# Earlier start of the mixer phase: reworked operand splits, staged attention reloads and residual prefetch at the end of the attention loop

A Trainium2 kernel in raw Bass, reviewed for correctness before it was run.

## The reference

~~~python
import jax, jax.numpy as jnp
from jax import lax
import numpy as np
D_MODEL = 1024
BATCH = 1
SEQ = 1024
DEPTH = 1
N_HEADS = 8
HEAD_DIM = 64
N_KV_HEADS = 2
GROUP = N_HEADS // N_KV_HEADS
ATTN_WIDTH = N_HEADS * HEAD_DIM
KV_WIDTH = 2 * N_KV_HEADS * HEAD_DIM
N_NSA_BRANCHES = 3
CMP_BLOCK = 32
CMP_STRIDE = 16
CMP_HIDDEN = 64
SEL_BLOCK = 64
SEL_TOP_N = 16
WINDOW = 512
Q_BLOCK = 128
POOL_GROUPS = 4
POOL_GROUP_DIM = 128
POOL_WIDTH = POOL_GROUPS * POOL_GROUP_DIM
POOL_WINDOWS = (2, 4, 8, 16)
N_MIXERS = 2
D_FF = 4 * D_MODEL
IN_WIDTH = ATTN_WIDTH + N_NSA_BRANCHES * KV_WIDTH + N_NSA_BRANCHES * N_HEADS + POOL_WIDTH + N_MIXERS * D_MODEL
EPS = 1e-6
NEG = -1e30
FORCE = 1e6
kernel_name = "nsa_pool_gated_hybrid"
def rmsnorm(x, g):
    xf = x.astype(jnp.float32)
    y = xf * lax.rsqrt(jnp.mean(xf * xf, axis=-1, keepdims=True) + EPS)
    return (y * g.astype(jnp.float32)).astype(x.dtype)
def alibi_slopes():
    s = np.array([2.0 ** (-8.0 * (h + 1) / N_HEADS) for h in range(N_HEADS)], dtype=np.float32)
    return jnp.asarray(s.reshape(N_KV_HEADS, GROUP))
def compress_kv(kv, pe, w1, w2):
    S = kv.shape[1]
    n_cmp = (S - CMP_BLOCK) // CMP_STRIDE + 1
    idx = jnp.arange(n_cmp)[:, None] * CMP_STRIDE + jnp.arange(CMP_BLOCK)[None, :]
    blocks = kv[:, idx] + pe[None, None, :, None, :]
    h = jax.nn.gelu(jnp.einsum('bclgd,ldh->bcgh', blocks, w1))
    return jnp.einsum('bcgh,he->bcge', h, w2)
def nsa_attention(q, k_cmp, v_cmp, k_slc, v_slc, k_win, v_win, gates):
    B, S = q.shape[0], q.shape[1]
    nb = S // Q_BLOCK
    n_sel = S // SEL_BLOCK
    top_n = min(SEL_TOP_N, n_sel)
    n_cmp = k_cmp.shape[1]
    slopes = alibi_slopes()
    scale = HEAD_DIM ** -0.5
    cmp_start = jnp.arange(n_cmp) * CMP_STRIDE
    cmp_end = cmp_start + CMP_BLOCK - 1
    sel_start = jnp.arange(n_sel) * SEL_BLOCK
    sel_end = sel_start + SEL_BLOCK - 1
    overlap = ((cmp_start[:, None] <= sel_end[None, :]) &
               (cmp_end[:, None] >= sel_start[None, :])).astype(jnp.float32)
    k_blocks = k_slc.reshape(B, n_sel, SEL_BLOCK, N_KV_HEADS, HEAD_DIM).transpose(0, 3, 1, 2, 4)
    v_blocks = v_slc.reshape(B, n_sel, SEL_BLOCK, N_KV_HEADS, HEAD_DIM).transpose(0, 3, 1, 2, 4)
    k_pad = jnp.pad(k_win, ((0, 0), (WINDOW, 0), (0, 0), (0, 0)))
    v_pad = jnp.pad(v_win, ((0, 0), (WINDOW, 0), (0, 0), (0, 0)))
    bi = jnp.arange(B)[:, None, None, None]
    gi = jnp.arange(N_KV_HEADS)[None, :, None, None]
    j = jnp.arange(n_sel)
    q_blocks = q.reshape(B, nb, Q_BLOCK, N_KV_HEADS, GROUP, HEAD_DIM).transpose(1, 0, 2, 3, 4, 5)
    g_blocks = gates.reshape(B, nb, Q_BLOCK, N_KV_HEADS, GROUP, N_NSA_BRANCHES).transpose(1, 0, 2, 3, 4, 5)
    def one_block(args):
        i, q_blk, g_blk = args
        q0 = i * Q_BLOCK
        t = q0 + jnp.arange(Q_BLOCK)
        qs = q_blk * scale
        dist_c = (t[:, None] - cmp_end[None, :]).astype(jnp.float32)
        mask_c = dist_c >= 0
        s_c = jnp.einsum('bqgrd,bcgd->bgrqc', qs, k_cmp).astype(jnp.float32)
        s_c = s_c - slopes[None, :, :, None, None] * dist_c
        p_c = jax.nn.softmax(jnp.where(mask_c, s_c, NEG), axis=-1) * mask_c
        o_c = jnp.einsum('bgrqc,bcgd->bqgrd', p_c.astype(v_cmp.dtype), v_cmp)
        imp = jnp.einsum('bgrqc,cj->bgqj', p_c, overlap)
        cur = t // SEL_BLOCK
        future = j[None, :] > cur[:, None]
        forced = (j[None, :] == 0) | (j[None, :] == cur[:, None]) | (j[None, :] == cur[:, None] - 1)
        imp = jnp.where(future, NEG, jnp.where(forced, FORCE, imp))
        top_val, top_idx = lax.top_k(imp, top_n)
        valid = top_val > NEG / 2
        k_g = k_blocks[bi, gi, top_idx]
        v_g = v_blocks[bi, gi, top_idx]
        pos_s = top_idx[..., None] * SEL_BLOCK + jnp.arange(SEL_BLOCK)
        dist_s = (t[None, None, :, None, None] - pos_s).astype(jnp.float32)
        mask_s = valid[..., None] & (dist_s >= 0)
        s_s = jnp.einsum('bqgrd,bgqnld->bgrqnl', qs, k_g).astype(jnp.float32)
        s_s = s_s - slopes[None, :, :, None, None, None] * dist_s[:, :, None]
        s_s = jnp.where(mask_s[:, :, None], s_s, NEG).reshape(B, N_KV_HEADS, GROUP, Q_BLOCK, top_n * SEL_BLOCK)
        p_s = jax.nn.softmax(s_s, axis=-1).reshape(B, N_KV_HEADS, GROUP, Q_BLOCK, top_n, SEL_BLOCK)
        o_s = jnp.einsum('bgrqnl,bgqnld->bqgrd', p_s.astype(v_g.dtype), v_g)
        k_w = lax.dynamic_slice_in_dim(k_pad, q0, WINDOW + Q_BLOCK, axis=1)
        v_w = lax.dynamic_slice_in_dim(v_pad, q0, WINDOW + Q_BLOCK, axis=1)
        pos_w = q0 - WINDOW + jnp.arange(WINDOW + Q_BLOCK)
        dist_wi = t[:, None] - pos_w[None, :]
        mask_w = (dist_wi >= 0) & (dist_wi < WINDOW) & (pos_w >= 0)[None, :]
        s_w = jnp.einsum('bqgrd,bkgd->bgrqk', qs, k_w).astype(jnp.float32)
        s_w = s_w - slopes[None, :, :, None, None] * dist_wi.astype(jnp.float32)
        p_w = jax.nn.softmax(jnp.where(mask_w, s_w, NEG), axis=-1)
        o_w = jnp.einsum('bgrqk,bkgd->bqgrd', p_w.astype(v_w.dtype), v_w)
        o = g_blk[..., 0:1] * o_c + g_blk[..., 1:2] * o_s + g_blk[..., 2:3] * o_w
        return o.reshape(B, Q_BLOCK, ATTN_WIDTH)
    out = lax.map(one_block, (jnp.arange(nb), q_blocks, g_blocks))
    return out.transpose(1, 0, 2, 3).reshape(B, S, ATTN_WIDTH)
def pool_mixer(u, w_pool, pool_scale):
    B, S, _ = u.shape
    uf = u.astype(jnp.float32)
    c = jnp.pad(jnp.cumsum(uf, axis=1), ((0, 0), (1, 0), (0, 0)))
    t = jnp.arange(S)
    outs = []
    for gidx, w in enumerate(POOL_WINDOWS):
        sl = slice(gidx * POOL_GROUP_DIM, (gidx + 1) * POOL_GROUP_DIM)
        lo = jnp.maximum(t + 1 - w, 0)
        cnt = (t + 1 - lo).astype(jnp.float32)
        mean = (c[:, 1:, sl] - c[:, lo, sl]) / cnt[None, :, None]
        outs.append(mean - uf[..., sl])
    p = jnp.stack(outs, axis=2).astype(u.dtype)
    y = jnp.einsum('bsgc,gcd->bsgd', p, w_pool).reshape(B, S, POOL_WIDTH)
    return y * pool_scale
def setup_inputs(seed: int = 0) -> dict:
    key = jax.random.key(seed)
    ks = jax.random.split(key, 16)
    def nrm(k, shape, fan_in):
        return jax.random.normal(k, shape, jnp.float32) * (fan_in ** -0.5)
    def gain(k, shape):
        return 1.0 + 0.02 * jax.random.normal(k, shape, jnp.float32)
    return {
        "x": jax.random.normal(ks[0], (BATCH, SEQ, D_MODEL), jnp.float32),
        "norm1_g": gain(ks[1], (DEPTH, D_MODEL)),
        "w_in": nrm(ks[2], (DEPTH, D_MODEL, IN_WIDTH), D_MODEL),
        "cmp_pe": 0.02 * jax.random.normal(ks[3], (DEPTH, 2, CMP_BLOCK, HEAD_DIM), jnp.float32),
        "cmp_w1": nrm(ks[4], (DEPTH, 2, CMP_BLOCK, HEAD_DIM, CMP_HIDDEN), CMP_BLOCK * HEAD_DIM),
        "cmp_w2": nrm(ks[5], (DEPTH, 2, CMP_HIDDEN, HEAD_DIM), CMP_HIDDEN),
        "w_attn_proj": nrm(ks[6], (DEPTH, ATTN_WIDTH, D_MODEL), ATTN_WIDTH),
        "w_pool": nrm(ks[7], (DEPTH, POOL_GROUPS, POOL_GROUP_DIM, POOL_GROUP_DIM), POOL_GROUP_DIM),
        "pool_scale": gain(ks[8], (DEPTH, POOL_WIDTH)),
        "w_pool_proj": nrm(ks[9], (DEPTH, POOL_WIDTH, D_MODEL), POOL_WIDTH),
        "w_out": nrm(ks[10], (DEPTH, D_MODEL, D_MODEL), D_MODEL),
        "norm2_g": gain(ks[11], (DEPTH, D_MODEL)),
        "w_ff1": nrm(ks[12], (DEPTH, D_MODEL, D_FF), D_MODEL),
        "w_ff2": nrm(ks[13], (DEPTH, D_FF, D_MODEL), D_FF),
        "final_g": gain(ks[14], (D_MODEL,)),
    }
def reference(x, norm1_g, w_in, cmp_pe, cmp_w1, cmp_w2, w_attn_proj, w_pool, pool_scale,
              w_pool_proj, w_out, norm2_g, w_ff1, w_ff2, final_g):
    B, S, _ = x.shape
    hk = N_KV_HEADS * HEAD_DIM
    o_q = 0
    o_kv = o_q + ATTN_WIDTH
    o_gate = o_kv + N_NSA_BRANCHES * KV_WIDTH
    o_pool = o_gate + N_NSA_BRANCHES * N_HEADS
    o_merge = o_pool + POOL_WIDTH
    for l in range(DEPTH):
        h = rmsnorm(x, norm1_g[l])
        proj = h @ w_in[l]
        q = proj[..., o_q:o_kv].reshape(B, S, N_KV_HEADS, GROUP, HEAD_DIM)
        kvs = [proj[..., o_kv + bidx * KV_WIDTH: o_kv + (bidx + 1) * KV_WIDTH] for bidx in range(N_NSA_BRANCHES)]
        k_c = kvs[0][..., :hk].reshape(B, S, N_KV_HEADS, HEAD_DIM)
        v_c = kvs[0][..., hk:].reshape(B, S, N_KV_HEADS, HEAD_DIM)
        k_s = kvs[1][..., :hk].reshape(B, S, N_KV_HEADS, HEAD_DIM)
        v_s = kvs[1][..., hk:].reshape(B, S, N_KV_HEADS, HEAD_DIM)
        k_w = kvs[2][..., :hk].reshape(B, S, N_KV_HEADS, HEAD_DIM)
        v_w = kvs[2][..., hk:].reshape(B, S, N_KV_HEADS, HEAD_DIM)
        nsa_gates = jax.nn.sigmoid(proj[..., o_gate:o_pool]).reshape(B, S, N_KV_HEADS, GROUP, N_NSA_BRANCHES)
        u_pool = proj[..., o_pool:o_merge]
        merge = jax.nn.sigmoid(proj[..., o_merge:]).reshape(B, S, N_MIXERS, D_MODEL)
        k_cmp = compress_kv(k_c, cmp_pe[l, 0], cmp_w1[l, 0], cmp_w2[l, 0])
        v_cmp = compress_kv(v_c, cmp_pe[l, 1], cmp_w1[l, 1], cmp_w2[l, 1])
        a = nsa_attention(q, k_cmp, v_cmp, k_s, v_s, k_w, v_w, nsa_gates) @ w_attn_proj[l]
        b = pool_mixer(u_pool, w_pool[l], pool_scale[l]) @ w_pool_proj[l]
        x = x + (merge[..., 0, :] * a + merge[..., 1, :] * b) @ w_out[l]
        h = rmsnorm(x, norm2_g[l])
        x = x + jnp.square(jax.nn.relu(h @ w_ff1[l])) @ w_ff2[l]
    return rmsnorm(x, final_g)
_drawn_inputs = setup_inputs
def setup_inputs(seed=0):
    import zlib
    import numpy as np
    out = dict(_drawn_inputs(seed))
    spreads = {}
    factors = {'norm1_g': 4.742,
     'cmp_pe': 200.0,
     'pool_scale': 18.338,
     'norm2_g': 13.312,
     'final_g': 23.653}
    for name, (base, spread) in spreads.items():
        noise = np.random.default_rng([zlib.crc32(name.encode()), seed]).standard_normal(out[name].shape)
        drawn = base * np.exp(spread * noise) if base else spread * noise
        out[name] = __import__('jax').numpy.asarray(drawn.astype(out[name].dtype))
    for name, factor in factors.items():
        out[name] = (out[name] * factor).astype(out[name].dtype)
    return out
~~~

## The kernel before

This version passed the check below.

Parts that the change does not touch are left out, as marked.

~~~python
import concourse.bass as bass
from concourse import mybir
from contextlib import ExitStack
def hybrid_trunk(nc, x, norm1_g, w_in, cmp_pe, cmp_w1, cmp_w2, w_attn_proj, w_pool, pool_scale,
                 w_pool_proj, w_out, norm2_g, w_ff1, w_ff2, final_g, out):
    f32 = mybir.dt.float32
    f32r = mybir.dt.float32r
    ALU = mybir.AluOpType
    ACT = mybir.ActivationFunctionType
    P = 128
    S, D = x.shape[1], x.shape[2]
    KT = D // P
    TT = S // P
    HALF = 512
    FF = w_ff1.shape[2]
    HEADS, HD, GROUPS = 8, 64, 2
    GR = HEADS // GROUPS
    WIN_TILES = 512 // P
    NCMP, CSTRIDE, CBLOCK = 63, 16, 32
    CP = 64
    CP_STEP = 128 // CSTRIDE
    NEG = -1e30
    EPS = 1e-6
    O_GATE = HEADS * HD + 3 * 2 * GROUPS * HD
    O_POOL = O_GATE + 3 * HEADS
    O_MERGE = O_POOL + 512
    NG = 3 * HEADS
    GW = 32 + NG
    PAD = 16
    U_POOL, U_GATE, U_KC, U_VC, U_KS, U_VS, U_KW, U_VW, U_Q = 0, 4, 5, 6, 7, 8, 9, 10, 11
    N1 = 15
    NZ = N1
# ... lines 33 to 35 left out
    HK = KT // 2
    PAIRS = FF // (2 * P)
    RP = 2
    ROUNDS = PAIRS // RP
    I_B11, I_B21, I_T2, I_T1, I_T3, I_B22, I_T4, N_PROD = 0, 1, 2, 3, 4, 5, 6, 7
    QUADS = KT // 4
    SETS = RP + QUADS
    ITEMS = SETS * N_PROD
    DONE_ROUND = RP * N_PROD + QUADS * 2 * N_PROD
    COPIES = 3 * RP + 8 * QUADS
    SUMS = 3 * RP + 6 * QUADS
    HALVES = 2 * KT
    FIN_STEP = KT + 1
    M_BIAS, M_KHID, M_VHID, M_CMP, M_POOL, M_VS, M_GATE, M_VW, N_MISC = 2, 3, 5, 6, 14, 15, 17, 18, 19
    GELU_C = 0.7978845608028654
# ... lines 51 to 57 left out
    with ctx:
        def sem(name):
            return ctx.enter_context(nc.semaphore(name))
        START = (nc.sbuf_base + 63) // 64 * 64
        END = nc.sbuf_usable_end
        cursor = [START]
        def size_of(shape):
            n = 4
            for d in shape[1:]:
# ... lines 67 to 94 left out
        ARENA = cursor[0]
        assert ARENA % 4096 == 0
        kS = place("kS", [P, GROUPS, S], f32r)
        kW = place("kW", [P, GROUPS, S], f32r)
        vS = place("vS", [P, TT, GROUPS, 2 * HD], f32r)
        vW = place("vW", [P, TT, GROUPS, 2 * HD], f32r)
        T1 = place("T1", [P, S])
        TW = place("TW", [P, (WIN_TILES + 1) * P])
        REGION = cursor[0]
        ORDER = [7, 1, 6, 2, 5, 3, 4, 0]
        ITER = [(g, i) for g in range(GROUPS) for i in ORDER]
        NIT = len(ITER)
        def n_slc(i):
            return (i + 1) * P
        def n_win(i):
            return min(i + 1, WIN_TILES + 1) * P
        def n_row(i):
            return n_slc(i) + n_win(i) + 2 * CP
        def blocks(i):
            return [("slc", kb) for kb in range(i + 1)] + \
                   [("win", kb) for kb in range(i + 1 - n_win(i) // P, i + 1)] + [("cmp", 0)]
        PB = [place("prob0", [P, GR, n_row(7)])]
        ostg = place("ostg", [HD, 2, GR * P])
        vC = place("vC", [P, GROUPS, 2 * HD], f32r)
        QUERIES = cursor[0]
# ... lines 120 to 122 left out
        STAGE = cursor[0]
# ... lines 124 to 128 left out
        GATE_STAGE = cursor[0]
        zst = place("zst", [P, 2, HALF])
        TC = place("TC", [P, CP_STEP * (TT - 1) + CP])
# ... lines 132 to 171 left out
        olo = place("olo", [P, 4, S], f32r)
        ylo = place("ylo", [P, 4, S], f32r)
        RAW = cursor[0]
        xT = place("xT", [P, KT, S])
        TAIL = cursor[0]
        xr = place("xr", [P, 2, D])
        mg = place("mg", [P, 2, 2, HALF])
        mt = place("mt", [P, 2, HALF])
        ct = place("ct", [P, 2, HALF])
        cursor[0] = max(RAW, QUERIES - size_of([P, 2, S]))
        oraw = [None, place("oraw1", [P, 2, S])]
        oraw[0] = place("oraw0", [P, 2, S])
        assert QUERIES <= cursor[0] - size_of([P, 2, S]) and cursor[0] <= TAIL
        def at(name, shape, offset, dt=f32):
            assert offset + size_of(shape) <= END + 24, name
            return nc.alloc_sbuf_tensor_at(name, shape, dt, offset=offset)
        TILE = HALF * 4
        WRAW, WHI, WLO, AHI, ALO = 4096, 4096 + 8192, 4096 + 16384, 4096 + 24576, 4096 + 24576 + 32768
        assert ALO + 32768 == ARENA and TAIL + 14 * TILE + 8192 - TILE <= END
        free_tiles = [ARENA + TILE * c for c in range(32)] + [TAIL + TILE * c for c in range(14)]
        dead_h0 = [base + 16384 + 4096 * c for base in (AHI, ALO) for c in range(4)]
        dead_h1 = [o + TILE for o in dead_h0]
        ops, raws = {}, {}
        for part in range(2):
            for j in range(HK):
                for name in ("A11", "A12", "A22", "S1", "S2", "S3", "S4"):
# ... lines 198 to 224 left out
        RING = 4
# ... lines 226 to 238 left out
        psU = ctx.enter_context(nc.psum_tensor("psU", [P, 4, HALF], f32))
        psX = ctx.enter_context(nc.psum_tensor("psX", [P, 4, HALF], f32))
        psS0 = psU[:, 0:2, :].rearrange("p b n -> p (b n)")
        psS1 = psU[:, 2:4, :].rearrange("p b n -> p (b n)")
        proj = nc.dram_tensor("proj_scratch", [N1 * P, S], f32).ap()
        oscr = nc.dram_tensor("attn_scratch", [HEADS * HD, S], f32).ap()
        zscr = nc.dram_tensor("gate_scratch", [2 * D, S], f32).ap()
        resid = nc.dram_tensor("residual_scratch", [D, S], f32).ap()
# ... lines 247 to 266 left out
        half_b, gelu_arg, gelu_tanh = sem("half_b"), sem("gelu_arg"), sem("gelu_tanh")
        k_ready = sem("k_ready")
        q_in = [sem("q_in0"), sem("q_in1")]
        q_hi, q_lo = sem("q_hi"), sem("q_lo")
        s_slc, s_win, m_slc, m_win = sem("s_slc"), sem("s_win"), sem("m_slc"), sem("m_win")
        nb_ready, exp_done, p_ready = sem("nb_ready"), sem("exp_done"), sem("p_ready")
        t_done, pt_hi, pt_lo, pv_done = sem("t_done"), sem("pt_hi"), sem("pt_lo"), sem("pv_done")
        o_half, o_ready = sem("o_half"), sem("o_ready")
        st_o = [sem("st_o0"), sem("st_o1")]
        o_in, yo_hi, yo_lo, z_ready = [sem("o_in0"), sem("o_in1")], sem("yo_hi"), sem("yo_lo"), sem("z_ready")
        mg_in = [sem("mg_in0"), sem("mg_in1")]
        ab_read, c_sum = sem("ab_read"), sem("c_sum")
        xr_in = [sem("xr_in0"), sem("xr_in1")]
        xr_t, xT_a, xT_v, c_hi, c_lo = sem("xr_t"), sem("xT_a"), sem("xT_v"), sem("c_hi"), sem("c_lo")
        res = [sem("res0"), sem("res1")]
        pre_ready, op_raw, op_hi, op_lo = sem("pre_ready"), sem("op_raw"), sem("op_hi"), sem("op_lo")
        up_in, dn_in = [sem(f"up_in{c}") for c in range(4)], [sem(f"dn_in{c}") for c in range(4)]
        t_ready, copied, summed = sem("t_ready"), sem("copied"), sem("summed")
        sq_ready = sem("sq_ready")
# ... lines 286 to 291 left out
        st_out = [sem("st_out0"), sem("st_out1")]
        def raw_need(n):
            twice = [c for c in range(N3, N4 + 1) if c <= n and c % 2 == n % 2]
            return 16 * (n // 2 + 1) + 16 * len(twice)
# ... lines 296 to 305 left out
        Z_STEPS = 2 * KT - 2
# ... lines 307 to 339 left out
        N_LAST = item(ROUNDS - 1, RP * N_PROD)
# ... lines 341 to 350 left out
        SUM_AT = {1: 0, 4: 1, 5: 2, 6: 3}
        SUM_TILE = (0, 2, 1, 3)
        HID_AT = {I_T2: 0, I_T3: 1, I_B22: 2, I_T4: 3}
        HID_NAME = ("A11", "A22", "A12", "S1")
        HID_LO = ("A11", "A22", "A12", "S2", "S1", "S3", "S4")
# ... lines 356 to 361 left out
        HI_ORDER = [(name, j) for j in range(HK) for name in ("A11", "S3")] + \
                   [(name, j) for j in range(HK) for name in ("A12", "A22", "S1", "S2", "S4")]
        LO_ORDER = [(name, j) for j in range(HK) for name in ("A11", "S3")] + \
                   [(name, j) for j in range(HK) for name in ("A12", "S2", "S1", "S4", "A22")]
        RAW_ORDER = [("S3", j) for j in range(HK)] + [(name, j) for j in range(HK) for name in ("S1", "S2", "S4")]
        PRODUCTS = (("A11", "X"), ("A12", "Z"), ("S2", "X"), ("S1", "Y"), ("S3", "X"), ("S4", "Y"), ("A22", "X"))
# ... lines 368 to 381 left out
        def _(sp):
# ... lines 383 to 410 left out
            def load_parts(n, slot, low, high):
                sp.wait_ge(w_hi, n - 1)
                sp.wait_ge(w_lo, n - 1)
                sp.dma_start(wraw[:, slot, 0:4], low).then_inc(w_raw[slot], 16)
                sp.dma_start(wraw[:, slot, 4:8], high).then_inc(w_raw[slot], 16)
# ... lines 416 to 471 left out
            def store_z(q, h):
                sp.wait_ge(z_ready, 2 * q + h + 1)
                sp.dma_start(zscr[q * P:(q + 1) * P, h * HALF:(h + 1) * HALF], zst[:, h]).then_inc(st_z[h], 16)
            def store_o(it):
                g, i = ITER[it]
                sp.wait_ge(o_ready, it + 1)
                dst = oscr[g * GR * HD:(g + 1) * GR * HD, i * P:(i + 1) * P].rearrange("(r d) t -> d r t", d=HD)
                sp.dma_start(dst, ostg[:, it % 2].rearrange("d (r t) -> d r t", r=GR)).then_inc(st_o[it % 2], 16)
            for s in range(2):
                sp.wait_ge(st_proj[s], 16 * ((N1 + 1 - s) // 2))
# ... lines 482 to 484 left out
                if 1 <= it <= Z_STEPS:
                    store_z(it, 1)
                if it >= 1:
                    store_o(it - 1)
                if it + 2 < NIT:
                    load_q(it + 2)
                if it < Z_STEPS:
                    load_unit(NZ + it + 4)
                    store_z(it + 1, 0)
            def load_o(g):
                for s in range(2):
                    sp.wait_ge(st_o[s], 16 * (NIT // GROUPS // 2) * (g + 1))
                sp.dma_start(oraw[g][:], oscr[g * 2 * P:(g + 1) * 2 * P, :].rearrange("(k p) t -> p k t", p=P)).then_inc(o_in[g], 16)
            zscr_m = zscr.rearrange("(m z p) t -> m p z t", z=2, p=P)
            def load_gates(m, peeled):
                for h in range(2):
                    if not peeled:
                        sp.wait_ge(ab_read, 2 * m + h - 1)
                    sp.dma_start(mg[:, h], zscr_m[bass.ds(m, 1), :, :, h * HALF:(h + 1) * HALF]
                                 .rearrange("a p z t -> p (a z) t")).then_inc(mg_in[h], 16)
            def load_x(t, peeled, slot):
                if not peeled:
                    sp.wait_ge(xr_t, t - 1)
                sp.dma_start(xr[:, slot], x[0, bass.ds(P * t, P), :]).then_inc(xr_in[slot], 16)
            sp.wait_ge(s_win, GR * NIT)
            load_o(0)
            sp.wait_ge(pv_done, first_block[NIT])
            load_x(0, True, 0)
            load_x(1, True, 1)
            store_o(NIT - 1)
            load_o(1)
            load_ab(N3 + 2, N3 % 2, 2)
            sp.wait_ge(yo_lo, 2)
            load_gates(0, True)
            for h in range(2):
                store_z(2 * KT - 1, h)
            load_x(2, False, 0)
            load_ab(N3 + 3, (N3 + 1) % 2, 3)
            load_gates(1, False)
            with sp.Fori(1, KT // 2 - 1) as j:
                for u in range(2):
                    load_x(2 * j + u + 1, False, (u + 1) % 2)
# ... lines 527 to 535 left out
            def store_res(m):
                for h in range(2):
                    cols = slice(h * HALF, (h + 1) * HALF)
                    sp.wait_ge(res[h], m + 1)
                    sp.dma_start(resid[m * P:(m + 1) * P, cols], xT[:, m, cols]).then_inc(st_res, 16)
            for m in range(2, KT):
                load(N4 + m, w_out_u[:, :, m * P:(m + 1) * P], (N4 + m) % 2)
# ... lines 543 to 554 left out
            def load_down(m, split):
                sp.wait_ge(w_lo, split)
                sp.dma_start(raw_dn[m % 4][:], w_ff2_u[:, HK * (ROUNDS - 1):HK * ROUNDS, m * P:(m + 1) * P]).then_inc(dn_in[m % 4], 16)
            N_SETS = SETS * (ROUNDS - 1) + RP
            for c in range(4):
                sp.wait_ge(w_lo, N5 - 1 + c // 2)
                load_set(0, c)
            for m in range(KT - 2, KT):
                store_res(m)
            for n in range(1, N_SETS):
                past = N5 + N_PROD * (n - 1)
                sp.wait_ge(w_lo, past + I_T1 + 1)
                load_set(n, 0)
                sp.wait_ge(t_ready, 4 * n)
                load_set(n, 2)
                sp.wait_ge(w_lo, past + I_T3 + 1)
                load_set(n, 1)
                sp.wait_ge(w_lo, past + I_B22 + 1)
                load_set(n, 3)
            for m in range(KT):
# ... lines 575 to 582 left out
            for i in range(HALVES):
                m, cols = i % KT, slice(i // KT * HALF, (i // KT + 1) * HALF)
                if i >= 4:
                    sp.wait_ge(ld_res[i % 4], 16 * (i // 4))
                sp.dma_start(xF[:, m, cols], resid[m * P:(m + 1) * P, cols]).then_inc(ld_res[i % 4], 16)
                if i == 7:
                    sp.dma_start(gfb[:], final_g.partition_broadcast(P)).then_inc(gf_in, 16)
# ... lines 590 to 673 left out
        def _(act):
# ... lines 675 to 717 left out
            h_high(7)
            def evac_proj(n, slot, col, reuse=None):
                act.wait_ge(u_done, 2 * n + 1)
                if reuse is not None:
                    act.wait_ge(st_proj[slot], reuse)
                nc.scalar.activation(stage[:, slot, 0:HALF], psU[:, proj_bank(n, 0)], ACT.Copy, scale=qscale[:, col]).then_inc(ev[0], 1)
            act.wait_ge(consts, 2)
            act.wait_ge(xs_ready, TT)
            def late_half_of_bias():
                act.wait_ge(misc, M_BIAS)
                nc.scalar.activation(cbh[:], psX[HD:P, (M_BIAS - 1) % 4, 0:4], ACT.Copy).then_inc(half_b, 1)
            def late_half_of(b):
                s = (M_KHID, M_VHID)[b]
                act.wait_ge(misc, s)
                nc.scalar.activation(cz[:], psX[HD:P, (s - 1) % 4, 0:P], ACT.Copy).then_inc(half_b, 1)
            def gelu_tanh_of(b):
                act.wait_ge(gelu_arg, b + 1)
                nc.scalar.activation(cz[:, 0:GROUPS * NCMP], cv[:, 0:GROUPS * NCMP], ACT.Tanh, scale=GELU_C).then_inc(gelu_tanh, 1)
            def value_hi(s, vt, q):
                act.wait_ge(misc, s)
                ps = psX[:, (s - 1) % 4].rearrange("p (t g d) -> p t g d", t=4, g=GROUPS)
                nc.scalar.activation(vt[:, 4 * q:4 * q + 4, :, 0:HD], ps, ACT.Copy).then_inc(v_hi, 1)
            def key_hi(dst, src, s):
                act.wait_ge(s, 32)
                nc.scalar.activation(dst[:], src[:], ACT.Copy).then_inc(k_hi, 1)
            def query_hi(it):
                act.wait_ge(q_in[it % 2], 32 * (it // 2 + 1))
                if it >= 2:
                    act.wait_ge(s_win, GR * (it - 1))
                nc.scalar.activation(qh[:, it % 2], qraw[:, it % 2], ACT.Copy).then_inc(q_hi, 1)
            for n in range(N1):
                if n:
# ... lines 750 to 781 left out
            def prob_hi(B, kind):
                act.wait_ge(t_done, B + 1)
                if B >= 2:
                    act.wait_ge(pv_done, B - 1)
                nc.scalar.activation(pth[:, B % 2], psX[:, B % 2], ACT.Copy).then_inc(pt_hi, 1)
            def out_half(it):
                act.wait_ge(pv_done, first_block[it + 1])
                if it >= 1:
                    act.wait_ge(o_ready, it)
                nc.scalar.activation(otmp[:], psX[HD:P, 2], ACT.Copy).then_inc(o_half, 1)
            def gate_hi(q, h):
                act.wait_ge(u_done, 2 * (NZ + q) + h + 1)
                if q:
                    act.wait_ge(st_z[h], 16 * q)
                nc.scalar.activation(zst[:, h], psX[:, 3], ACT.Tanh, scale=0.5).then_inc(z_ready, 1)
            split_hi(NZ + 1, (NZ + 1) % 2, raw_need(NZ + 1))
            for r in range(GR):
                for k in range(3):
                    exponentials(0, r, k)
                if r == 0:
                    gate_hi(0, 0)
            gate_hi(0, 1)
            for it in range(NIT):
                for r in range(GR):
                    if r == 0 and 1 <= it <= Z_STEPS:
# ... lines 807 to 812 left out
                        gate_hi(it + 1, 0)
                    if r == 1 and it + 2 < NIT:
                        query_hi(it + 2)
                    todo = chunk(it, r)
                    for k in range(max(len(todo), 3)):
                        if k < len(todo):
                            prob_hi(todo[k][0], todo[k][1])
                        if k < 3 and it + 1 < NIT:
                            exponentials(it + 1, r, k)
                out_half(it)
            def part_hi(dst, src):
                nc.scalar.activation(dst, src, ACT.Copy).then_inc(yo_hi, 1)
            split_hi(N3, N3 % 2, raw_need(N3))
            for h in range(2):
                part_hi(yhi[:, :, h * HALF:(h + 1) * HALF], yraw[:, :, h * HALF:(h + 1) * HALF])
            act.wait_ge(o_in[0], 16)
            part_hi(ohi[:, 0:2], oraw[0][:])
            act.wait_ge(o_in[1], 16)
            for h in range(2):
                part_hi(ohi[:, 2:4, h * HALF:(h + 1) * HALF], oraw[1][:, :, h * HALF:(h + 1) * HALF])
            gate_hi(2 * KT - 1, 1)
            act.wait_ge(yo_lo, 5)
            def mixed(m, u):
                act.wait_ge(xr_t, m + 1)
                nc.scalar.activation(xT[:, 0:4, bass.ds(P * m, P)],
                                     psX[:, 2 * u].rearrange("p (k t) -> p k t", k=4), ACT.Copy).then_inc(xT_a, 1)
                for h in range(2):
                    act.wait_ge(c_sum, 2 * m + h + 1)
                    nc.scalar.activation(ahi[:, bass.ds(m, 1), h * HALF:(h + 1) * HALF], ct[:, h:h + 1], ACT.Copy,
                                         scale=0.5).then_inc(c_hi, 1)
            with act.Fori(0, KT // 2) as j:
# ... lines 844 to 847 left out
            def item_hi(g):
# ... lines 849 to 865 left out
                else:
                    act.wait_ge(u_done, up_done(PAIRS - 1, N_PROD - 1))
                nc.scalar.activation(weights_of(g)[0], raw_of(g), ACT.Copy).then_inc(w_hi, 1)
            def op_high(name, j):
                dst = ops[name, j, 0][:]
                if name in ("S1", "S2", "S4"):
                    act.wait_ge(op_raw, RAW_ORDER.index((name, j)) + 1)
                    nc.scalar.activation(dst, raws[name, j][:], ACT.Copy).then_inc(op_hi, 1)
                elif name == "S3":
                    act.wait_ge(op_raw, RAW_ORDER.index((name, j)) + 1)
                    nc.scalar.activation(dst, raws[name, j][:], ACT.Copy, scale=g2[:, j:j + 1]).then_inc(op_hi, 1)
                else:
                    m, h = {"A11": (j, 0), "A12": (j + HK, 0), "A22": (j + HK, 1)}[name]
                    act.wait_ge(res[h], m + 1)
                    nc.scalar.activation(dst, xT[:, m, h * HALF:(h + 1) * HALF], ACT.Copy, scale=g2[:, m:m + 1]).then_inc(op_hi, 1)
            def pre_product(j):
                nc.scalar.activation(raws["S1", j][:], xT[:, j, HALF:], ACT.Copy, scale=g2[:, j:j + 1]).then_inc(pre_ready, 1)
            COPY_AT = {0: (0, "X"), I_T2: (1, "X"), I_T1: (2, "Y"), I_T4: (3, "X")}
            def copy_up(p, i):
# ... lines 885 to 887 left out
                if r:
                    act.wait_ge(added[b][q], 16 * QUADS * r)
                nc.scalar.activation(sums[b][q][:], up_bank(p, which), ACT.Copy).then_inc(copied, 1)
            def square_x(m, h):
                act.wait_ge(sq_sum, 2 * m + h)
# ... lines 893 to 992 left out
        def _(dve):
# ... lines 994 to 1108 left out
            for n in range(N1):
# ... lines 1110 to 1150 left out
                if n == 12:
# ... lines 1152 to 1157 left out
                    link(nc.vector.tensor_scalar(gates[:].rearrange("p t h b -> p (t h b)"), gate_t[:], 1.0, 0.5, ALU.add, ALU.mult))
                    nc.vector.tensor_scalar(gates[:, 0, :, 0:1], gates[:, 0, :, 0:1], cvalid[:, 0:1], None, ALU.mult).then_inc(misc_ev, 1)
                    value_lo(vW, 0, 3)
                    value_lo(vW, 1, 4)
                if n == 13:
                    key_lo(1, kW, ldA)
            def maxima(it, r):
# ... lines 1165 to 1172 left out
                if it >= 2 and r == 0:
                    dve.wait_ge(t_done, first_block[it - 1])
                dve.wait_ge(s_slc, e + 1)
                nc.vector.tensor_tensor_reduce(out=row[:, r, 0:a], in0=psS0[:, 0:a], in1=T1[:, S - a:S], scale=1.0, scalar=-3e38,
                                               op0=ALU.add, op1=ALU.max, accum_out=mx[:, it % 2, r, 0:1]).then_inc(m_slc, 1)
                dve.wait_ge(s_win, e + 1)
                nc.vector.tensor_tensor_reduce(out=row[:, r, a:b], in0=psS1[:, 0:b - a], in1=TW[:, (WIN_TILES + 1) * P - (b - a):],
                                               scale=1.0, scalar=-3e38, op0=ALU.add, op1=ALU.max, accum_out=mx[:, it % 2, r, 1:2])
                nc.vector.tensor_tensor_reduce(out=row[:, r, b + CP:b + 2 * CP], in0=psS1[:, b - a:b - a + CP],
                                               in1=TC[:, CP_STEP * (TT - 1 - i):CP_STEP * (TT - 1 - i) + CP], scale=1.0,
                                               scalar=-3e38, op0=ALU.add, op1=ALU.max, accum_out=mx[:, it % 2, r, 2:3]).then_inc(m_win, 1)
                dve.wait_ge(m_win, e + 1)
                nc.vector.tensor_scalar(nb[:, it % 2, r], mx[:, it % 2, r], -2.0 ** -(head + 1), None, ALU.mult).then_inc(nb_ready, 1)
            def weights(it, r):
                g, i = ITER[it]
# ... lines 1188 to 1197 left out
                nc.vector.tensor_scalar(row[:, r, lo - CP:lo], row[:, r, lo:hi], w[:, 2:3], None, ALU.mult)
                nc.vector.tensor_scalar(row[:, r, lo:hi], row[:, r, lo:hi], w[:, 2:3], None, ALU.mult).then_inc(p_ready, 1)
            def prob_lo(B, kind):
                dve.wait_ge(pt_hi, B + 1)
                if kind == "cmp":
                    dst, part = pth, slice(CP, P)
                else:
                    dst, part = ptl, slice(0, P)
                nc.vector.tensor_tensor(dst[part, B % 2], psX[part, B % 2], pth[part, B % 2].bitcast(f32),
                                        ALU.subtract).then_inc(pt_lo, 1)
            def out_sum(it):
                dve.wait_ge(o_half, it + 1)
                if it >= 2:
                    dve.wait_ge(st_o[it % 2], 16 * (it // 2))
                nc.vector.tensor_tensor(ostg[:, it % 2], psX[0:HD, 2], otmp[:], ALU.add).then_inc(o_ready, 1)
            split_lo(NZ + 1, (NZ + 1) % 2)
            for r in range(GR):
                maxima(0, r)
                if r:
                    weights(0, r - 1)
            weights(0, GR - 1)
            for it in range(NIT):
                for r in range(GR):
                    if r == 0 and it:
                        out_sum(it - 1)
# ... lines 1223 to 1226 left out
                    todo = chunk(it, r)
                    own = min(len(todo), 3) if r == GR - 1 else None
                    for k in range(len(todo) + 1):
                        if k == min(len(todo), 1) and r and it + 1 < NIT:
                            weights(it + 1, r - 1)
                        if k == own and it + 1 < NIT:
                            weights(it + 1, r)
                        if k < len(todo):
                            prob_lo(todo[k][0], todo[k][1])
            out_sum(NIT - 1)
            def part_lo(dst, src, hi, count):
                dve.wait_ge(yo_hi, count)
                nc.vector.tensor_tensor(dst, src, hi.bitcast(f32), ALU.subtract).then_inc(yo_lo, 1)
            dve.wait_ge(w_lo, N3)
            split_lo(N3, N3 % 2)
            for h in range(2):
                cols = slice(h * HALF, (h + 1) * HALF)
                part_lo(ylo[:, :, cols], yraw[:, :, cols], yhi[:, :, cols], h + 1)
            part_lo(olo[:, 0:2], oraw[0][:], ohi[:, 0:2], 3)
            for h in range(2):
                cols = slice(h * HALF, (h + 1) * HALF)
                part_lo(olo[:, 2:4, cols], oraw[1][:, :, cols], ohi[:, 2:4, cols], h + 4)
            for h in range(2):
                dve.wait_ge(st_z[h], 16 * 2 * KT)
            def mix(n, m, u):
                dve.wait_ge(xr_t, m + 1)
                nc.vector.tensor_copy(xT[:, 4:8, bass.ds(P * m, P)],
                                      psX[:, 2 * u + 1].rearrange("p (k t) -> p k t", k=4)).then_inc(xT_v, 1)
                for h in range(2):
                    dve.wait_ge(u_done, 2 * n + h + 1)
                    dve.wait_ge(mg_in[h], 16 * (m + 1))
# ... lines 1258 to 1264 left out
                for h in range(2):
                    cols = slice(h * HALF, (h + 1) * HALF)
                    dve.wait_ge(c_hi, 2 * m + h + 1)
                    nc.vector.scalar_tensor_tensor(out=alo[:, bass.ds(m, 1), cols], in0=ct[:, h:h + 1], scalar=0.5,
                                                   in1=ahi[:, bass.ds(m, 1), cols].bitcast(f32), op0=ALU.mult,
                                                   op1=ALU.subtract).then_inc(c_lo, 1)
                dve.wait_ge(c_lo, 2 * m + 2)
            with dve.Fori(0, KT // 2) as j:
# ... lines 1273 to 1278 left out
            def item_lo(g):
                dve.wait_ge(w_hi, N5 + g + 1)
                hi, lo = weights_of(g)
                nc.vector.tensor_tensor(lo, raw_of(g), hi.bitcast(f32), ALU.subtract).then_inc(w_lo, 1)
            def combine(g):
                n, i = divmod(g, N_PROD)
                if g >= N_LAST or i > I_T1:
                    return
                if i == 0:
                    dve.wait_ge(up_in[1], 16 * (n + 1))
                    nc.vector.tensor_tensor(b11, b12, b11, ALU.subtract).then_inc(t_ready, 1)
                elif i == 1:
                    dve.wait_ge(t_ready, 4 * n + 1)
                    dve.wait_ge(up_in[3], 16 * (n + 1))
                    nc.vector.tensor_tensor(t2[:], b11, b22, ALU.subtract).then_inc(t_ready, 1)
                elif i == 2:
                    nc.vector.tensor_tensor(b12, b22, b12, ALU.subtract).then_inc(t_ready, 1)
                else:
                    dve.wait_ge(t_ready, 4 * n + 2)
                    nc.vector.tensor_tensor(t2[:], b21, t2[:], ALU.add).then_inc(t_ready, 1)
            def op_rawly(name, j):
                m = j + HK
                dst = raws[name, j][:]
                if name == "S3":
                    nc.vector.tensor_tensor(dst, xT[:, j, 0:HALF], xT[:, j, HALF:], ALU.subtract).then_inc(op_raw, 1)
                    return
                if name == "S1":
# ... lines 1306 to 1315 left out
            def op_low(name, j):
                dve.wait_ge(op_hi, HI_ORDER.index((name, j)) + 1)
                hi, lo = ops[name, j, 0][:].bitcast(f32), ops[name, j, 1][:]
                if name in ("S1", "S2", "S4"):
                    nc.vector.tensor_tensor(lo, raws[name, j][:], hi, ALU.subtract).then_inc(op_lo, 1)
                    return
                if name == "S3":
# ... lines 1323 to 1326 left out
                nc.vector.scalar_tensor_tensor(out=lo, in0=src, scalar=g2[:, col:col + 1], in1=hi, op0=ALU.mult,
                                               op1=ALU.subtract).then_inc(op_lo, 1)
            def residual(m, h):
                n, cols = N4 + m, slice(h * HALF, (h + 1) * HALF)
                dve.wait_ge(u_done, 2 * n + h + 1)
                nc.vector.tensor_tensor(xT[:, m, cols], psU[:, 2 * (m % 2) + h], xT[:, m, cols], ALU.add).then_inc(res[h], 1)
                dve.wait_ge(res[h], m + 1)
            def add_square(m, h):
# ... lines 1335 to 1377 left out
            SUM_BANK = ("Z", "X", "Y", "X")
# ... lines 1379 to 1499 left out
        def _(pe):
# ... lines 1501 to 1569 left out
            J = CBLOCK // 2
            JS = CSTRIDE // 2
# ... lines 1572 to 1659 left out
            def scores(it, r):
# ... lines 1661 to 1673 left out
                if e >= 1:
                    pe.wait_ge(m_win, e)
                for c in range(0, w, HALF):
                    n = min(HALF, w - c)
# ... lines 1678 to 1680 left out
                nc.tensor.matmul(psS1[:, w:w + CP], qh[:, s, r], kC[:, g], start=True, stop=False)
                nc.tensor.matmul(psS1[:, w:w + CP], ql[:, s, r], kC[:, g], start=False, stop=True).then_inc(s_win, 1)
            def turn(it, B, kind, kb):
                g, i = ITER[it]
# ... lines 1685 to 1687 left out
                for r in range(GR):
                    last = nc.tensor.transpose(psX[:, B % 2, r * P:(r + 1) * P], PB[it % 2][:, r, col:col + P], ident[:])
                last.then_inc(t_done, 1)
            def values(it, B, kind, kb):
                g, i = ITER[it]
                first, final = B == first_block[it], B == first_block[it + 1] - 1
                if first and it >= 1:
                    pe.wait_ge(o_ready, it)
                v = {"slc": vS[:, kb, g], "win": vW[:, kb, g], "cmp": vC[:, g]}[kind]
                if kind == "cmp":
                    pe.wait_ge(pt_lo, B + 1)
                    last = nc.tensor.matmul(psX[:, 2], v, pth[:, B % 2], start=first, stop=final)
                else:
# ... lines 1701 to 1703 left out
                    last = nc.tensor.matmul(psX[:, 2], v, ptl[:, B % 2], start=False, stop=final)
                last.then_inc(pv_done, 1)
            def gates(q, lo, hi):
                n, slot = NZ + q, (NZ + q) % 2
                for h, k in [divmod(c, KT) for c in range(lo, hi)]:
                    if h == 0 and k == 0:
                        pe.wait_ge(w_lo, n + 1)
                    if k == 0 and (q or h):
                        pe.wait_ge(z_ready, 2 * q + h)
                    last = three(psX[:, 3], slot, k, k, ahi, alo, slice(h * HALF, (h + 1) * HALF), k == 0, k == KT - 1)
                    if k == KT - 1:
# ... lines 1715 to 1737 left out
                        gates(q, share[2 * k], share[2 * k + 1])
                        if previous:
                            values(it, *previous)
                        previous = (B, kind, kb)
                        gates(q, share[2 * k + 1], share[2 * k + 2])
                values(it, *previous)
            gates(2 * KT - 1, KT + GR, 2 * KT)
            pe.wait_ge(m_slc, GR * NIT)
            pe.wait_ge(m_win, GR * NIT)
            def mixers(n, slot, m, t_slot, peeled):
                if peeled is None:
                    pe.wait_ge(xr_in[t_slot], 8 * m - 8 * t_slot + 16)
                    pe.wait_ge(xT_a, m - 1)
                    pe.wait_ge(xT_v, m - 1)
                else:
                    pe.wait_ge(xr_in[t_slot], 16)
                    if peeled == 1:
                        pe.wait_ge(z_ready, 4 * KT)
                for k in range(KT):
                    last = nc.tensor.transpose(psX[:, 2 * t_slot + k // 4, (k % 4) * P:(k % 4 + 1) * P], xr[:, t_slot, k * P:(k + 1) * P], ident[:])
                last.then_inc(xr_t, 1)
                pe.wait_ge(w_lo, n + 1)
                def pool_part(h):
                    for k in range(4):
                        three(psU[:, 2 * h + 1], slot, k, 4 + k, yhi, ylo, slice(h * HALF, (h + 1) * HALF), k == 0, k == 3)
                def attention_part(h):
                    for k in range(4):
                        if peeled == 0 and k % 2 == 0:
                            pe.wait_ge(yo_lo, 3 if k == 0 else 4 + h)
                        last = three(psU[:, 2 * h], slot, k, k, ohi, olo, slice(h * HALF, (h + 1) * HALF), k == 0, k == 3)
                    last.then_inc(u_done, 1)
                if peeled == 0:
                    for h in range(2):
                        pe.wait_ge(yo_lo, h + 1)
                        pool_part(h)
                    for h in range(2):
                        attention_part(h)
                else:
                    for h in range(2):
                        pe.wait_ge(ab_read, 2 * m + h - 1)
                        pool_part(h)
                        attention_part(h)
            for m in range(2):
                mixers(N3 + m, (N3 + m) % 2, m, m, m)
            with pe.Fori(1, KT // 2) as j:
                for u in range(2):
                    mixers(N3 + u + 2 * j, (N3 + u) % 2, 2 * j + u, u, None)
            def out_before(m, first):
                def before(h, k):
                    if k == 0 and first:
                        pe.wait_ge(ab_read, 2 * KT - 1 + m)
                    if first:
# ... lines 1790 to 1795 left out
            def up_product(p, i):
# ... lines 1797 to 1799 left out
                ps = up_bank(p, which)
                pe.wait_ge(w_lo, N5 + g + 1)
                r, q = divmod(p, RP)
                if i == 0 and r == 0:
# ... lines 1804 to 1827 left out
            def down_product(r, d, i, e):
# ... lines 1829 to 1832 left out
                if e == 0:
                    pe.wait_ge(w_lo, N5 + g + 1)
                if i == 0 and d:
                    pe.wait_ge(relued, 4 * (RP * r + e) + 4)
# ... lines 1837 to 1912 left out
_INS = ['x', 'norm1_g', 'w_in', 'cmp_pe', 'cmp_w1', 'cmp_w2', 'w_attn_proj', 'w_pool', 'pool_scale',
        'w_pool_proj', 'w_out', 'norm2_g', 'w_ff1', 'w_ff2', 'final_g']
_OUTS = [((1, 1024, 1024), 'float32')]
def kernel(**inputs):
# ... lines 1917 to 1922 left out
    for name in _INS:
        a = _np.ascontiguousarray(inputs[name])
        arrays[f"in_{name}_dram"] = a
        args.append(nc.dram_tensor(f"in_{name}_dram", a.shape, _mybir.dt.from_np(a.dtype), kind="ExternalInput").ap())
    for i, (shape, dtype) in enumerate(_OUTS):
        dt = _mybir.dt.from_np(_np.dtype(dtype))
        args.append(nc.dram_tensor(f"out_{i}_dram", shape, dt, kind="ExternalOutput").ap())
# ... lines 1930 to 1934 left out
~~~

## The change

The change shortens the hand-over from the attention loop to the mixer phase. The weight split of unit `N3` and half of the pool operand split move into the last attention iteration. The first two residual tiles are prefetched into the future `olo` space (`xr_pre`), and both are transposed before any mixer matmul. The second group's attention output is reloaded in two pieces, so that only the last query block waits for its own store. `oraw1` also moves into the `olo` space, where the low-part subtraction overwrites it in place.

~~~diff
--- before.py
+++ after.py
@@ -103,8 +103,9 @@
         REGION = cursor[0]
         ORDER = [7, 1, 6, 2, 5, 3, 4, 0]
         ITER = [(g, i) for g in range(GROUPS) for i in ORDER]
         NIT = len(ITER)
+        assert ORDER[-1] == 0 and NIT % 4 == 0
         def n_slc(i):
             return (i + 1) * P
         def n_win(i):
             return min(i + 1, WIN_TILES + 1) * P
@@ -177,15 +178,17 @@
         xr = place("xr", [P, 2, D])
         mg = place("mg", [P, 2, 2, HALF])
         mt = place("mt", [P, 2, HALF])
         ct = place("ct", [P, 2, HALF])
-        cursor[0] = max(RAW, QUERIES - size_of([P, 2, S]))
-        oraw = [None, place("oraw1", [P, 2, S])]
-        oraw[0] = place("oraw0", [P, 2, S])
+        cursor[0] = max(RAW + size_of([P, 2, S]), QUERIES)
+        oraw = [place("oraw0", [P, 2, S])]
         assert QUERIES <= cursor[0] - size_of([P, 2, S]) and cursor[0] <= TAIL
         def at(name, shape, offset, dt=f32):
             assert offset + size_of(shape) <= END + 24, name
             return nc.alloc_sbuf_tensor_at(name, shape, dt, offset=offset)
+        OLO = ARENA + 32768
+        xr_pre = at("xr_pre", [P, 2, D], OLO)
+        oraw.append(at("oraw1", [P, 2, S], OLO + size_of([P, 2, S])))
         TILE = HALF * 4
         WRAW, WHI, WLO, AHI, ALO = 4096, 4096 + 8192, 4096 + 16384, 4096 + 24576, 4096 + 24576 + 32768
         assert ALO + 32768 == ARENA and TAIL + 14 * TILE + 8192 - TILE <= END
         free_tiles = [ARENA + TILE * c for c in range(32)] + [TAIL + TILE * c for c in range(14)]
@@ -272,9 +275,9 @@
         nb_ready, exp_done, p_ready = sem("nb_ready"), sem("exp_done"), sem("p_ready")
         t_done, pt_hi, pt_lo, pv_done = sem("t_done"), sem("pt_hi"), sem("pt_lo"), sem("pv_done")
         o_half, o_ready = sem("o_half"), sem("o_ready")
         st_o = [sem("st_o0"), sem("st_o1")]
-        o_in, yo_hi, yo_lo, z_ready = [sem("o_in0"), sem("o_in1")], sem("yo_hi"), sem("yo_lo"), sem("z_ready")
+        o_in, yo_hi, yo_lo, z_ready = [sem("o_in0"), sem("o_in1"), sem("o_in2")], sem("yo_hi"), sem("yo_lo"), sem("z_ready")
         mg_in = [sem("mg_in0"), sem("mg_in1")]
         ab_read, c_sum = sem("ab_read"), sem("c_sum")
         xr_in = [sem("xr_in0"), sem("xr_in1")]
         xr_t, xT_a, xT_v, c_hi, c_lo = sem("xr_t"), sem("xT_a"), sem("xT_v"), sem("c_hi"), sem("c_lo")
@@ -490,12 +493,11 @@
                     load_q(it + 2)
                 if it < Z_STEPS:
                     load_unit(NZ + it + 4)
                     store_z(it + 1, 0)
-            def load_o(g):
-                for s in range(2):
-                    sp.wait_ge(st_o[s], 16 * (NIT // GROUPS // 2) * (g + 1))
-                sp.dma_start(oraw[g][:], oscr[g * 2 * P:(g + 1) * 2 * P, :].rearrange("(k p) t -> p k t", p=P)).then_inc(o_in[g], 16)
+            def load_o(g, lo, hi, s):
+                src = oscr[g * 2 * P:(g + 1) * 2 * P, lo:hi].rearrange("(k p) t -> p k t", p=P)
+                sp.dma_start(oraw[g][:, :, lo:hi], src).then_inc(s, 16)
             zscr_m = zscr.rearrange("(m z p) t -> m p z t", z=2, p=P)
             def load_gates(m, peeled):
                 for h in range(2):
                     if not peeled:
@@ -504,18 +506,25 @@
                                  .rearrange("a p z t -> p (a z) t")).then_inc(mg_in[h], 16)
             def load_x(t, peeled, slot):
                 if not peeled:
                     sp.wait_ge(xr_t, t - 1)
-                sp.dma_start(xr[:, slot], x[0, bass.ds(P * t, P), :]).then_inc(xr_in[slot], 16)
-            sp.wait_ge(s_win, GR * NIT)
-            load_o(0)
-            sp.wait_ge(pv_done, first_block[NIT])
+                dst = xr_pre if peeled else xr
+                sp.dma_start(dst[:, slot], x[0, bass.ds(P * t, P), :]).then_inc(xr_in[slot], 16)
+            sp.wait_ge(m_win, GR * NIT)
+            sp.wait_ge(t_done, first_block[NIT - 1])
             load_x(0, True, 0)
             load_x(1, True, 1)
+            for slot in range(2):
+                sp.wait_ge(st_o[slot], 16 * (NIT // GROUPS // 2))
+            load_o(0, 0, S, o_in[0])
+            sp.wait_ge(st_o[0], 16 * (NIT // 2))
+            sp.wait_ge(st_o[1], 16 * (NIT // 2 - 1))
+            load_o(1, P, S, o_in[1])
             store_o(NIT - 1)
-            load_o(1)
+            sp.wait_ge(st_o[1], 16 * (NIT // 2))
+            load_o(1, 0, P, o_in[2])
             load_ab(N3 + 2, N3 % 2, 2)
-            sp.wait_ge(yo_lo, 2)
+            sp.wait_ge(yo_lo, 3)
             load_gates(0, True)
             for h in range(2):
                 store_z(2 * KT - 1, h)
             load_x(2, False, 0)
@@ -793,8 +802,10 @@
                 act.wait_ge(u_done, 2 * (NZ + q) + h + 1)
                 if q:
                     act.wait_ge(st_z[h], 16 * q)
                 nc.scalar.activation(zst[:, h], psX[:, 3], ACT.Tanh, scale=0.5).then_inc(z_ready, 1)
+            def part_hi(dst, src):
+                nc.scalar.activation(dst, src, ACT.Copy).then_inc(yo_hi, 1)
             split_hi(NZ + 1, (NZ + 1) % 2, raw_need(NZ + 1))
             for r in range(GR):
                 for k in range(3):
                     exponentials(0, r, k)
@@ -818,21 +829,25 @@
                         if k < len(todo):
                             prob_hi(todo[k][0], todo[k][1])
                         if k < 3 and it + 1 < NIT:
                             exponentials(it + 1, r, k)
+                    if it == NIT - 1 and r == 0:
+                        split_hi(N3, N3 % 2, raw_need(N3))
+                    if it == NIT - 1 and r == 1:
+                        act.wait_ge(s_win, GR * NIT)
+                        part_hi(yhi[:, 0:2, 0:HALF], yraw[:, 0:2, 0:HALF])
+                    if it == NIT - 1 and r == GR - 1:
+                        part_hi(yhi[:, 2:4, 0:HALF], yraw[:, 2:4, 0:HALF])
                 out_half(it)
-            def part_hi(dst, src):
-                nc.scalar.activation(dst, src, ACT.Copy).then_inc(yo_hi, 1)
-            split_hi(N3, N3 % 2, raw_need(N3))
-            for h in range(2):
-                part_hi(yhi[:, :, h * HALF:(h + 1) * HALF], yraw[:, :, h * HALF:(h + 1) * HALF])
+            part_hi(yhi[:, :, HALF:], yraw[:, :, HALF:])
+            gate_hi(2 * KT - 1, 1)
             act.wait_ge(o_in[0], 16)
             part_hi(ohi[:, 0:2], oraw[0][:])
             act.wait_ge(o_in[1], 16)
+            act.wait_ge(o_in[2], 16)
             for h in range(2):
                 part_hi(ohi[:, 2:4, h * HALF:(h + 1) * HALF], oraw[1][:, :, h * HALF:(h + 1) * HALF])
-            gate_hi(2 * KT - 1, 1)
-            act.wait_ge(yo_lo, 5)
+            act.wait_ge(yo_lo, 6)
             def mixed(m, u):
                 act.wait_ge(xr_t, m + 1)
                 nc.scalar.activation(xT[:, 0:4, bass.ds(P * m, P)],
                                      psX[:, 2 * u].rearrange("p (k t) -> p k t", k=4), ACT.Copy).then_inc(xT_a, 1)
@@ -1209,8 +1224,11 @@
                 dve.wait_ge(o_half, it + 1)
                 if it >= 2:
                     dve.wait_ge(st_o[it % 2], 16 * (it // 2))
                 nc.vector.tensor_tensor(ostg[:, it % 2], psX[0:HD, 2], otmp[:], ALU.add).then_inc(o_ready, 1)
+            def part_lo(dst, src, hi, count):
+                dve.wait_ge(yo_hi, count)
+                nc.vector.tensor_tensor(dst, src, hi.bitcast(f32), ALU.subtract).then_inc(yo_lo, 1)
             split_lo(NZ + 1, (NZ + 1) % 2)
             for r in range(GR):
                 maxima(0, r)
                 if r:
@@ -1232,21 +1250,21 @@
                         if k == own and it + 1 < NIT:
                             weights(it + 1, r)
                         if k < len(todo):
                             prob_lo(todo[k][0], todo[k][1])
+                    if it == NIT - 1 and r == 1:
+                        dve.wait_ge(w_lo, N3)
+                        split_lo(N3, N3 % 2)
+            dve.wait_ge(t_done, first_block[NIT - 1])
+            part_lo(ylo[:, 0:2, 0:HALF], yraw[:, 0:2, 0:HALF], yhi[:, 0:2, 0:HALF], 1)
             out_sum(NIT - 1)
-            def part_lo(dst, src, hi, count):
-                dve.wait_ge(yo_hi, count)
-                nc.vector.tensor_tensor(dst, src, hi.bitcast(f32), ALU.subtract).then_inc(yo_lo, 1)
-            dve.wait_ge(w_lo, N3)
-            split_lo(N3, N3 % 2)
+            part_lo(ylo[:, 2:4, 0:HALF], yraw[:, 2:4, 0:HALF], yhi[:, 2:4, 0:HALF], 2)
+            part_lo(ylo[:, :, HALF:], yraw[:, :, HALF:], yhi[:, :, HALF:], 3)
+            dve.wait_ge(xr_t, 2)
+            part_lo(olo[:, 0:2], oraw[0][:], ohi[:, 0:2], 4)
             for h in range(2):
                 cols = slice(h * HALF, (h + 1) * HALF)
-                part_lo(ylo[:, :, cols], yraw[:, :, cols], yhi[:, :, cols], h + 1)
-            part_lo(olo[:, 0:2], oraw[0][:], ohi[:, 0:2], 3)
-            for h in range(2):
-                cols = slice(h * HALF, (h + 1) * HALF)
-                part_lo(olo[:, 2:4, cols], oraw[1][:, :, cols], ohi[:, 2:4, cols], h + 4)
+                part_lo(olo[:, 2:4, cols], oraw[1][:, :, cols], ohi[:, 2:4, cols], h + 5)
             for h in range(2):
                 dve.wait_ge(st_z[h], 16 * 2 * KT)
             def mix(n, m, u):
                 dve.wait_ge(xr_t, m + 1)
@@ -1743,41 +1761,45 @@
                 values(it, *previous)
             gates(2 * KT - 1, KT + GR, 2 * KT)
             pe.wait_ge(m_slc, GR * NIT)
             pe.wait_ge(m_win, GR * NIT)
+            def turn_residual(src, t_slot):
+                for k in range(KT):
+                    last = nc.tensor.transpose(psX[:, 2 * t_slot + k // 4, (k % 4) * P:(k % 4 + 1) * P], src[:, t_slot, k * P:(k + 1) * P], ident[:])
+                last.then_inc(xr_t, 1)
             def mixers(n, slot, m, t_slot, peeled):
                 if peeled is None:
                     pe.wait_ge(xr_in[t_slot], 8 * m - 8 * t_slot + 16)
                     pe.wait_ge(xT_a, m - 1)
                     pe.wait_ge(xT_v, m - 1)
-                else:
-                    pe.wait_ge(xr_in[t_slot], 16)
-                    if peeled == 1:
-                        pe.wait_ge(z_ready, 4 * KT)
-                for k in range(KT):
-                    last = nc.tensor.transpose(psX[:, 2 * t_slot + k // 4, (k % 4) * P:(k % 4 + 1) * P], xr[:, t_slot, k * P:(k + 1) * P], ident[:])
-                last.then_inc(xr_t, 1)
+                    turn_residual(xr, t_slot)
                 pe.wait_ge(w_lo, n + 1)
                 def pool_part(h):
                     for k in range(4):
                         three(psU[:, 2 * h + 1], slot, k, 4 + k, yhi, ylo, slice(h * HALF, (h + 1) * HALF), k == 0, k == 3)
                 def attention_part(h):
                     for k in range(4):
                         if peeled == 0 and k % 2 == 0:
-                            pe.wait_ge(yo_lo, 3 if k == 0 else 4 + h)
+                            pe.wait_ge(yo_lo, 4 if k == 0 else 5 + h)
                         last = three(psU[:, 2 * h], slot, k, k, ohi, olo, slice(h * HALF, (h + 1) * HALF), k == 0, k == 3)
                     last.then_inc(u_done, 1)
                 if peeled == 0:
                     for h in range(2):
-                        pe.wait_ge(yo_lo, h + 1)
+                        pe.wait_ge(yo_lo, h + 2)
                         pool_part(h)
                     for h in range(2):
                         attention_part(h)
                 else:
                     for h in range(2):
                         pe.wait_ge(ab_read, 2 * m + h - 1)
                         pool_part(h)
                         attention_part(h)
+            pe.wait_ge(xr_in[0], 16)
+            turn_residual(xr_pre, 0)
+            pe.wait_ge(xr_in[1], 16)
+            pe.wait_ge(o_ready, NIT)
+            pe.wait_ge(z_ready, 4 * KT)
+            turn_residual(xr_pre, 1)
             for m in range(2):
                 mixers(N3 + m, (N3 + m) % 2, m, m, m)
             with pe.Fori(1, KT // 2) as j:
                 for u in range(2):
~~~

## The check

The check is the build for the chip, then a run in the instruction-level simulator with its race detector on. The run must end, and the outputs must be finite and agree with the reference within bounds. The ways it can end:

A. it passes
B. a data race: two accesses to the same memory (SBUF, PSUM or DRAM) that nothing orders, a PSUM bank conflict among them
C. a semaphore race: a wait that different increments can meet, or an increment or clear that is not ordered with a wait and can change what the wait sees
D. deadlock or hang: instructions wait on each other for ever, whether the build finds the cycle, the simulator stops, or the run times out
E. NaN or inf turns up in an output or on the way
F. wrong values: finite, but they differ from the reference by more than the check allows
G. a read of memory that was never written or still holds another tile's data, or an access out of bounds
H. the build refuses the kernel: no space, an operand or instruction that the hardware rules do not allow, or a check of the builder such as low-precision accumulation
I. the chip stops the program with an error

## The review, before the run

Byte offsets below are relative to `ARENA`. The asserts and sizes give kS 0, kW 8192, vS 16384, vW 24576, T1 32768, TW 36864, PB[0] 39424..68096, ostg 68096, vC 72192 and QUERIES 73216. Four 16 KiB hi/lo operands from `ARENA` put olo at 32768, ylo at 49152 and RAW at 65536.

**xr_pre (32768..40960).** It covers T1, TW and the first 1536 bytes of PB[0].
- SP waits `m_win >= 64`. DVE runs in order, so every T1 and TW read is finished.
- SP also waits `t_done >= first_block[NIT - 1]`. PB[0] serves even iterations only, the last being 14, so its last transpose is finished.
- The later overwrite by `olo[:, 0:2]` follows `dve.wait_ge(xr_t, 2)`. Safe.

**oraw1 (40960..49152).** It lies inside PB[0] and equals `olo[:, 2:4]` exactly.
- ACT waits `o_in[1]` and `o_in[2]` before reading. DVE waits `yo_hi` 5 or 6 before subtracting in place.
- While DVE works on half 0, ACT reads only half 1. Safe.

**oraw0.** It stays at 73728, over the queries. `m_win` follows `s_win`, so the old ordering still holds transitively.

**DRAM `oscr`.**
- Group 0 needs 4 stores per slot, which is 64.
- Before `load_o(1, P, S, ...)`, slot 0 needs 8 stores (128) and slot 1 needs 7 (112). All of these are already issued.
- The one store left is iteration 15 with i=0, columns 0..127, and `ORDER[-1] == 0` is asserted. The early load reads columns 128..1023, so the two are disjoint.
- The last load waits for 128 on `st_o[1]`. Each new `o_in` semaphore has one DMA.

**yo_hi / yo_lo.**
- The order on both sides is: y 0:2 first half, y 2:4 first half, y second half, o 0:2, o 2:4 first half, o 2:4 second half.
- PE waits `h + 2`, then 4, then `5 + h`. ACT waits 6, and SP waits 3 before `mg` is loaded. All match.

**PSUM.**
- `turn_residual(xr_pre, 0)` writes psX banks 0 and 1. PE waited `pt_lo` for every block within its `values`, so those reads are over.
- Slot 1 writes banks 2 and 3. `o_ready >= NIT` covers `out_half` and `out_sum`, and `z_ready >= 32` covers the last gate.
- psU reuse still follows `m_slc` and `m_win`.

**Deadlock.**
- `split_hi(N3)` needs a load that SP issues at about iteration 12, and the release of unit 29, consumed two iterations earlier.
- DVE `split_lo(N3)` waits on that split, behind DVE's own wait for `w_lo` at `N3`.
- `gate_hi(2 * KT - 1, 1)` needs PE work placed before PE's new waits.
- SP's `yo_lo >= 3` does not depend on the residual transposes or the last gate store. No cycle found.

**ylo (49152..65536).** It lies over PB[0] only, and `dve.wait_ge(t_done, first_block[NIT - 1])` precedes the first write.

**xT and xr.**
- ACT writes xT after `yo_lo >= 6`, which follows the last ostg store through `o_in[2]`.
- DVE keeps its `st_z` wait.
- `load_x(2)` into `xr` comes after `yo_lo >= 3`, hence after the last `pv_done`.

**Uninitialised reads and numerics.** The two loads fill all of oraw1 (128 + 896 columns). The arithmetic is unchanged.

**Least trusted place.** `part_hi(yhi[:, 0:2, 0:HALF], ...)` runs on ACT inside iteration 15, ordered only by `s_win >= 64`. That is right if yhi lies over kS/kW (0..16384). If yhi were the second operand, over vS/vW, it would race with the remaining `values` matmuls. The placement line is not shown. The explicit `act.wait_ge(s_win, GR * NIT)` fits the key region, and the ohi writes stay after `out_half`, which fits ohi over the values. One further semaphore is unlikely to exceed the 256 that the Trainium skill's front page gives.

Chances: A 80, B 11, C 2, D 3, E 0.5, F 1.5, G 1, H 1, I 0.
Forecast: A

## The result

The version passed the check. It also gave the right result on a Trainium2 chip.

## Why

The simulator run with its race detector passed, and a chip run gave the right result. No ablation is shown, so every slip named below is not run. Addresses are bytes past `ARENA`. They assume that `olo` starts at 32768, as `OLO = ARENA + 32768` suggests; the lines placing the operands before it are left out.

**Residual prefetch over live tables.** `xr_pre` takes 32768 to 40960, which is `T1`, `TW` and the first 1536 bytes of `PB[0]`. DVE reads both tables in `maxima`. SP therefore waits `sp.wait_ge(m_win, GR * NIT)`, whose last increment sits on the last reduction of the last head. It also waits `sp.wait_ge(t_done, first_block[NIT - 1])`, after which no transpose reads `PB[0]`. By itself, the old `s_win` wait shows only that PE wrote the scores; it would not keep the DMA off a table DVE was still reading.

**`oraw1` moved.** Its old place was 65536 to 73728, over the end of `PB[0]`, `ostg` and `vC`. `load_o(1, P, S, o_in[1])` now precedes `store_o(NIT - 1)`, so at the old place it would have landed on the output staging before its last store. The new place, 40960 to 49152, equals `olo[:, 2:4]`. DVE overwrites each half in place only after `yo_hi` reaches 5 or 6, that is, after ACT has read that half.

**Two-piece reload.** Before the early piece, slot 0 must show 16 * 8 = 128 and slot 1 must show 16 * 7 = 112. Exactly those 15 stores are issued by then. The missing store is that of iteration 15, where `ORDER[-1]` gives i = 0 and columns 0 to 127, while the early piece reads from column 128. With another last entry the load and the store would have met in `oscr`; the new assert excludes this. Stores of one slot never overlap in flight, because `dve.wait_ge(st_o[it % 2], 16 * (it // 2))` precedes the next write of that slot and the store waits for that write. Partial increments of two stores therefore cannot add up to 112.

**Early transposes in `psX`.** Slot 1 writes banks 2 and 3. In ACT's order `gate_hi(2 * KT - 1, 1)` follows `out_half`, so `z_ready` at 32 covers both ACT reads. It does not cover DVE's `out_sum`, which also reads bank 2. `pe.wait_ge(o_ready, NIT)` covers that. Without it PE could have written the bank while DVE read it.

**No cycle.** In code order, PE waits for `z_ready` at 32 before the second transpose group. DVE waits for `xr_t` at 2 after its third `yo_lo` increment. ACT runs the last `gate_hi` before `act.wait_ge(yo_lo, 6)`. Had that `gate_hi` stood below the wait, ACT would have waited for DVE, DVE for PE and PE for ACT.

**Counts.** The y split now has three increments and the o split three more. PE's waits moved to `h + 2`, then 4, then `5 + h`, ACT's to 6 and SP's to 3. Leaving PE at `h + 1` would have let the first pool half start with `ylo[:, 2:4]` unwritten.

**Not settled.** The places of `yhi`, `ohi`, `yraw` and `PB[1]` are left out. That `part_hi(yhi[:, 0:2, 0:HALF], ...)` meets no live value tile rests on the passing race detector, not on a printed address; the wait for `s_win` covers the score matmuls, not `values`.

## On a chip

The chip run gave the right result, but a single result cannot show every timing. The Trainium skill's page "PSUM — Partial Sum Buffer" says that the hardware does not arbitrate two engines on one bank and quadrant, so the hand-over of `psX` banks 2 and 3 rests on the code's semaphores, `o_ready` and `z_ready`, holding in every run.

## The review in hindsight

The forecast of A was right. The deciding steps were the byte map of `xr_pre` and `oraw1` against the attention buffers, and the count that leaves only "iteration 15 with i=0, columns 0..127" outstanding at the early load. The PSUM step also named both waits that guard banks 2 and 3.

There is one flaw of form. The review says that four operands "put olo at 32768" without a caveat, but the place of `olo` rests on an assumed order of those operands, not on a printed line. The review did admit the same gap for `yhi`, called it the least trusted place, and reasoned from `act.wait_ge(s_win, GR * NIT)` that the region is the keys. The pass agrees with that without proving the address. The review also found no cycle, but its deadlock step did not set out DVE's wait for `xr_t` or ACT's wait for `yo_lo` at 6 among the links.

## What to carry to other kernels

When a load is moved earlier, list by byte range what still lives at its destination, and wait on the last reader or writer of each tenant: here DVE's `m_win` for the tables and PE's `t_done` for the probabilities. When PE work is moved ahead of a wait that used to cover it, ask which engines still read those PSUM banks and make sure that a wait covers each reader. When a split is cut into more pieces, recount every wait on its semaphore, on every engine. The Trainium skill's page "DMA: Bandwidth & Descriptors" warns that partial increments of two transfers in flight can meet one wait, so check that transfers sharing a semaphore are serialised before trusting an intermediate total.
